# A change to a kernel

A Trainium2 kernel in raw Bass. Each change is traced through the code before it is run; then its result is given, and at the end why.

## The inputs

From the reference program:

~~~python
D_MODEL = 1024
BATCH = 1
SEQ = 512
DEPTH = 1
SSD_HEADDIM = 64
SSD_HEADS = 24
SSD_INNER = SSD_HEADS * SSD_HEADDIM
SSD_GROUPS = 4
SSD_STATE = 128
SSD_CONV = 5
SSD_CHUNK = 128
SSD_BC = 2 * SSD_GROUPS * SSD_STATE
XBC_DIM = SSD_INNER + SSD_BC
S5_GROUP = 16
S5_WIDTH = 768
S5_GROUPS = S5_WIDTH // S5_GROUP
S5_STATE = 64
N_BRANCHES = 2
IN_COLS = SSD_INNER + XBC_DIM + 2 * SSD_HEADS + S5_WIDTH + N_BRANCHES * D_MODEL
SPLITS = (SSD_INNER, SSD_INNER + XBC_DIM, SSD_INNER + XBC_DIM + 2 * SSD_HEADS,
          SSD_INNER + XBC_DIM + 2 * SSD_HEADS + S5_WIDTH)
N_EXPERTS = 16
EXPERT_FF = 2816
CAPACITY_FACTOR = 2
DEEPNORM_ALPHA = (2.0 * DEPTH) ** 0.25
DEEPNORM_BETA = (8.0 * DEPTH) ** -0.25
LN_EPS = 1e-5
RMS_EPS = 1e-5
F32 = jnp.float32
kernel_name = "hybrid_ssd_s5_ec_moe_deepnorm"
~~~

The reference program's inputs, by name, type and shape:

~~~text
x: float32 [1, 512, 1024]
w_in: float32 [1, 1024, 6960]
conv_w: float32 [1, 5, 2560]
conv_b: float32 [1, 2560]
ssd_a_log_f: float32 [1, 24]
ssd_a_log_b: float32 [1, 24]
ssd_dt_bias_f: float32 [1, 24]
ssd_dt_bias_b: float32 [1, 24]
ssd_d: float32 [1, 24]
ssd_norm_g: float32 [1, 1536]
w_out_ssd: float32 [1, 1536, 1024]
s5_a_re_f: float32 [1, 48, 64]
s5_a_im_f: float32 [1, 48, 64]
s5_log_step_f: float32 [1, 48]
s5_a_re_b: float32 [1, 48, 64]
s5_a_im_b: float32 [1, 48, 64]
s5_log_step_b: float32 [1, 48]
s5_b_re: float32 [1, 48, 64, 16]
s5_b_im: float32 [1, 48, 64, 16]
s5_c_re: float32 [1, 48, 16, 64]
s5_c_im: float32 [1, 48, 16, 64]
s5_d: float32 [1, 768]
w_glu_a: float32 [1, 768, 1024]
w_glu_b: float32 [1, 768, 1024]
w_o: float32 [1, 1024, 1024]
ln1_g: float32 [1, 1024]
ln1_b: float32 [1, 1024]
w_router: float32 [1, 1024, 16]
w_e1: float32 [1, 16, 1024, 2816]
w_e3: float32 [1, 16, 1024, 2816]
w_e2: float32 [1, 16, 2816, 1024]
ln2_g: float32 [1, 1024]
ln2_b: float32 [1, 1024]
~~~

## The kernel

This version passes the check below. Parts that the changes do not touch are left out, as marked.

~~~python
from contextlib import ExitStack
import numpy as np
import concourse.bass as bass
from concourse import mybir
F32 = mybir.dt.float32
ALU = mybir.AluOpType
ACT = mybir.ActivationFunctionType
AX = mybir.AxisListType
P = 128
D_MODEL, SEQ = 1024, 512
KT = D_MODEL // P
TT = SEQ // P
HEADS, HEADDIM, GROUPS = 24, 64, 4
HG = HEADS // GROUPS
GI = HG * HEADDIM
INNER = HEADS * HEADDIM
XBC = INNER + 2 * GROUPS * P
CONV = 5
S5_W, S5_K, S5_P = 768, 16, 64
S5_G = S5_W // S5_K
GP = S5_G // 2
# ... lines 22 to 49 left out
class Space:
    def __init__(self, arena, at, end):
        self.arena, self.at, self.end = arena, at, end
    def take(self, *shape, parts=P):
        n = int(np.prod(shape))
        v = self.arena[0:parts, self.at:self.at + n]
        self.at += n
        assert self.at <= self.end, (self.at, self.end)
        if len(shape) > 1:
            names = "abcdef"[:len(shape)]
            v = v.rearrange(f"p ({' '.join(names)}) -> p {' '.join(names)}", **dict(zip(names, shape)))
        return v
# ... lines 62 to 106 left out
def encoder(nc, A, out):
# ... lines 108 to 113 left out
    FIRST_Z = FIRST_XBC + XBC // 512
# ... lines 115 to 119 left out
    FIRST_MIX = FIRST_Z + GROUPS
    NW = 2
# ... lines 122 to 128 left out
    with ExitStack() as ctx:
        WORDS = 57040
        arena = ctx.enter_context(nc.sbuf_tensor("arena", [P, WORDS], F32))
        ps = ctx.enter_context(nc.psum_tensor("ps", [P, 8, 512], F32))
        def sem(name):
            return ctx.enter_context(nc.semaphore(name))
# ... lines 135 to 148 left out
        wring = Space(arena, W0, WORDS).take(NW, KT, 512)
# ... lines 150 to 152 left out
        top = W0 - router_words - S5_W // P * SEQ - INNER // P * SEQ
        H = Space(arena, top, W0)
        yT = H.take(INNER // P, SEQ)
        s5_end = H.at
        ysT = H.take(S5_W // P, SEQ)
        w_r, logit_rows = H.take(2, KT, EXPERTS), H.take(2, EXPERTS)
        uT = ysT
        S = Space(arena, R.at, s5_end)
# ... lines 161 to 172 left out
        small = S.take(31, 2, GP)
# ... lines 174 to 195 left out
        S = Space(arena, R.at, top)
# ... lines 197 to 210 left out
        S = Space(arena, S.at, top)
        dmat, emat, gmat = S.take(2, HG, P), S.take(HG, P), S.take(2, HG, P)
        S = Space(arena, S2.at - 4 * SEQ, top)
        diff_f, diff_b = S.take(HG, P), S.take(HG, P)
        bc_prod = S.take(SEQ)
        cum_rows = S.take(2, 2, HG, P)
        state_bank = (2, 3)
        S = Space(arena, late_at, top)
        small_at = S.at
        mix = S.take(TT, D_MODEL)
        mixT = S.take(2, KT, P)
        mix_end = S.at
        aside_at = S.at
        x_res = S.take(TT, D_MODEL)
        lnrow = S.take(2, D_MODEL)
        h = S.take(TT, D_MODEL)
        stats, mv = S.take(2, 6), S.take(TT, 4)
        hT = S.take(KT, P)
        ring_at = S.at
# ... lines 230 to 236 stand in the diff
        acc = x_res
        ASIDE = 7
        unit_place, unit_behind = ring_places(unit_size, ring_at, WORDS, {ASIDE: aside_at})
        S = Space(arena, small_at, mix_end)
        slot_no = S.take(CAP)
        aff, slotv = S.take(TT, EXPERTS), S.take(TT, EXPERTS)
        S3 = Space(arena, S.at, small_at + D_MODEL)
# ... lines 244 to 249 left out
        over = Space(arena, S3.at, mix_end).take(TT, 2, EXPERTS)
        hid = S.take(FF)
        sel, selg = S.take(TT, 2, CAP), S.take(TT, 2, CAP)
        selgT = S.take(TT, P)
# ... lines 254 to 263 stand in the diff
        var_ready std_ready h_ready xres_loaded ln_loaded hT_ps hT_copied wr_loaded logit_ps max_ready
        rexp_done aff_ready affT_ps late_consts threshold_ready threshold_ps over_ready slot_ps wr_scaled rows_ps
        sel_ready xin_ps xin_copied
# ... lines 267 to 270 left out
        slice_loaded = [sem(f"slice_loaded_{i}") for i in range(NW)]
# ... lines 272 to 276 left out
        for i, (which, p, j) in enumerate(GROUPS_E):
# ... lines 278 to 283 left out
            elif which == 2 and j == BLOCKS - 1:
# ... lines 285 to 292 left out
        def _(sp):
            for c in range(TT):
                sp.dma_start(x_nat[:, c], A["x"][0][P * c:P * c + P]).then_inc(x_loaded[c], 16)
            def released(i):
                if i < FIRST_GATE:
                    return (s.u_ps, U_SLICES[i + 1]) if i < 3 else (s.dt_ps, 1)
                if i < FIRST_XBC:
                    return s.gate_ps, TT * (i - FIRST_GATE + 1)
                if i < FIRST_Z:
# ... lines 302 to 311 stand in the diff
                    if i >= NW:
                        sp.wait_ge(*released(i - NW))
                    src = w_rows[name].rearrange("(k p) n -> p k n", p=P)[:, k0:k0 + nk, c0:c0 + w]
                    sp.dma_start(wring[:, i % NW, 0:nk, 0:w], src).then_inc(slice_loaded[i % NW], 16)
            def toeplitz_blocks(q):
                sp.wait_ge(s.toep_built, q + 1)
                sp.dma_start(toep_dram.rearrange("(g j) w -> j g w", j=2 * S5_K)[:, QB * q:QB * q + QB, :],
                             toep.rearrange("p g i k -> p g (i k)")).then_inc(s.toep_stored, 16)
                sp.wait_ge(s.toep_stored, 16 * (q + 1))
                for b in range(2):
                    for t in range(T):
# ... lines 323 to 325 left out
                        sp.dma_start(M[r0:r0 + S5_K, QB * q:QB * q + QB, b * T * S5_K:(b + 1) * T * S5_K], src).then_inc(s.toep_loaded, 16)
            def y_to_dram(q):
                sp.wait_ge(s.y5_copied, q + 1)
                for b in range(2):
                    for t in range(T):
                        r0 = b * T * S5_K + t * S5_K
                        dst = y_dram.rearrange("(g b k) t c -> b t k g c", b=2, k=S5_K)[b, t, :, QB * q:QB * q + QB, :]
                        sp.dma_start(dst, y5[r0:r0 + S5_K].rearrange("p (g c) -> p g c", g=QB)).then_inc(s.y5_stored, 16)
            slices(0, FIRST_GATE + 1)
            sp.dma_start(w_r[:, 0], A["w_router"][0].rearrange("(k p) e -> p k e", p=P)).then_inc(s.wr_loaded, 16)
            sp.wait_ge(s.u_stored, 16 * (S5_W // P))
            for b in range(2):
                for t in range(T):
                    r0 = b * T * S5_K + t * S5_K
                    sp.dma_start(U[r0:r0 + S5_K], u_dram.rearrange("(g b j) s c -> b s j g c", b=2, j=S5_K)[b, t]).then_inc(s.u_loaded, 16)
            slices(FIRST_GATE + 1, FIRST_GATE + 2)
            sp.wait_ge(s.m_cleared, 1)
# ... lines 343 to 352 left out
            sp.wait_ge(s.y5_stored, 16 * 2 * T * NQ)
            sp.wait_ge(s.g_stored, 16 * GATES)
            sp.wait_ge(s.cum_stored, 16)
            for i in range(GROUPS * TT):
                g, c = divmod(i, TT)
                if i >= 2:
                    sp.wait_ge(s.diff_ready, i - 1)
                rows = cum_dram[:, HEADS * c + HG * g:HEADS * c + HG * g + HG, :].rearrange("d h q -> d (h q)")
                sp.dma_start(cum_rows[:, i % 2].rearrange("p d h q -> p d (h q)"), rows.partition_broadcast(P)).then_inc(cum_loaded[i % 2], 16)
# ... lines 362 to 365 left out
            sp.wait_ge(s.gate_ready, (GROUPS - 1) * TT)
            sp.dma_start(ty5, y_dram.rearrange("(n p) t c -> p n (t c)", p=P)).then_inc(s.yT5_loaded, 16)
            slices(FIRST_MIX + 1, FIRST_MIX + 2)
            sp.wait_ge(s.yt_copied, 3 * GROUPS * TT)
            sp.wait_ge(s.g_stored, 16 * GATES)
            for half in range(2):
                for j in range(2):
                    sp.dma_start(sg[:, half, j], g_dram[2 * half + j]).then_inc(s.sg_loaded, 16)
# ... lines 374 to 379 stand in the diff
            sp.wait_ge(s.mix_ready, 2 * TT)
            for u, n_ in enumerate(unit_size):
                which, p, j = GROUPS_E[u // 2]
                rows = (256 * j, 2) if which < 2 else (BANKS[j][0], BANKS[j][1] // P)
                if u == ASIDE:
                    sp.wait_ge(s.h_ready, TT)
                elif unit_place[u] + n_ > W0 - router_words and unit_behind[u] is None:
                    sp.wait_ge(s.wo_ps, 2 * TT)
                    sp.wait_ge(s.max_ready, TT)
                freed = [v for v in (unit_behind[u], u - LANDINGS) if v is not None and v >= 0]
                if freed:
                    sp.wait_ge(*unit_released[max(freed)])
                if u < 2 * BY_ROWS:
                    for e in range(2):
                        src = w_e[which][2 * p + e][rows[0]:rows[0] + P * rows[1]].rearrange("(p k) d -> k p d", k=rows[1])[u % 2]
                        at = unit_place[u] + FF * e
                        sp.dma_start(arena[:, at:at + FF], src).then_inc(unit_loaded[u % LANDINGS], 16)
                else:
                    src = w_e[which][2 * p + u % 2][rows[0]:rows[0] + P * rows[1]].rearrange("(p k) d -> p (k d)", k=rows[1])
                    sp.dma_start(arena[:, unit_place[u]:unit_place[u] + n_], src).then_inc(unit_loaded[u % LANDINGS], 16)
            for c in range(TT):
                sp.wait_ge(*((s.ln2_ready, c + 1) if c < TT - 1 else (s.ln2_last, 1)))
                sp.dma_start(out[0][P * c:P * c + P], acc[:, c, :]).then_inc(s.out_stored, 16)
            sp.wait_ge(s.out_stored, 16 * TT)
        def state_maps(eng, n, tmp, q):
            if q >= 1:
                eng.wait_ge(s.in_ready, q)
            gs = slice(QB * q, QB * q + QB)
            tmp = [x.rearrange("p (g i k) -> p g i k", g=QB, k=S5_K) for x in tmp]
            for d in range(2):
# ... lines 410 to 420 left out
                else:
                    ins.then_inc(s.w_ready, 1)
                    eng.wait_ge(s.w_ready, q + 1)
                    n.wait()
        @block.gpsimd
        def _(pool):
# ... lines 427 to 529 left out
            pool.wait_ge(s.yT5_loaded, 16)
            for k in range(S5_W // P):
                pool.tensor_copy(ysT[:, k, :].rearrange("p (c s) -> p c s", s=T),
                                 ty5[:, k, :].rearrange("p (s c) -> p c s", s=T)).then_inc(s.ysT_ready, 1)
# ... lines 534 to 540 left out
            for c in range(TT - 1):
                pool.wait_ge(s.ln2_scaled, c + 1)
                pool.tensor_tensor(acc[:, c, :], acc[:, c, :], lnrow[:, 1, :], ALU.add).then_inc(s.ln2_ready, 1)
        @block.scalar
        def _(act):
            n = Steps(act, s.act_step)
            def f(out, in_, func, **kw):
                return act.activation(out, in_, func, **kw)
# ... lines 549 to 564 left out
            for d, side in enumerate("fb"):
                c = slice(d * HEADS, (d + 1) * HEADS)
                act.dma_start(dt_bias[:, c], A["ssd_dt_bias_" + side][0].partition_broadcast(P)).then_inc(s.broadcasts_loaded, 16)
                act.dma_start(a_neg[:, c], A["ssd_a_log_" + side][0].partition_broadcast(P)).then_inc(s.broadcasts_loaded, 16)
            act.dma_start(d_row, A["ssd_d"][0].partition_broadcast(P)).then_inc(s.broadcasts_loaded, 16)
            for r, name in enumerate(("s5_b_re", "s5_b_im")):
# ... lines 571 to 581 stand in the diff
                  ACT.Copy).then_inc(s.u_copied, 1)
                act.wait_ge(s.u_copied, c + 1)
                act.dma_start(u_dram[P * c:P * (c + 1)], uT[:, c, :].rearrange("p (s c) -> p s c", s=T)).then_inc(s.u_stored, 16)
                if c == 3:
                    act.wait_ge(s.rot_angle, 1)
                    f(rot_flat[1], ang, ACT.Sin)
                    f(ang_half, ang, ACT.Sin, scale=0.5).then_inc(s.rot_sin, 1)
            act.wait_ge(s.dt_abs, 1)
            f(w_end[:, :, :], w_end[:, :, :], ACT.Exp, scale=-1.0).then_inc(s.dt_exp, 1)
            act.wait_ge(s.dt_exp, 1)
            f(w_end[:, :, :], w_end[:, :, :], ACT.Ln, bias=ones[:, 0:1]).then_inc(s.dt_ln, 1)
            act.wait_ge(s.broadcasts_loaded, 80)
            f(a_neg, a_neg, ACT.Exp).then_inc(s.dt_ln, 1)
            def input_blocks(q):
                act.wait_ge(s.w_ready, q + 1)
# ... lines 597 to 605 left out
                r.then_inc(s.in_ready, 1)
            def output_blocks(q):
                act.wait_ge(s.v_ready, q + 1)
                if q >= 2:
                    act.wait_ge(s.y5_ps, q - 1)
# ... lines 611 to 615 left out
                r.then_inc(s.bd_ready, 1)
            def gate(t, bank):
                act.wait_ge(s.gate_ps, t + 1)
                if t >= 1:
                    act.wait_ge(s.g_stored, 16 * t)
                f(gstage, ps[:, bank, :], ACT.Sigmoid).then_inc(s.gate_copied, 1)
                act.wait_ge(s.gate_copied, t + 1)
                act.dma_start(g_dram[t // TT, :, t % TT, :], gstage).then_inc(s.g_stored, 16)
            def first_channels(t, bank):
                act.wait_ge(s.gate_ps, t + 1)
                f(xraw0[:, t - GATES, 2:2 + SEQ], ps[:, bank, :], ACT.Copy).then_inc(s.gate_copied, 1)
# ... lines 627 to 638 left out
            H = HEADS
# ... lines 640 to 711 left out
            def z_gate(g, c):
                act.wait_ge(s.z_ps, g * TT + c + 1)
                if g >= 2 and c == 0:
                    act.wait_ge(s.gate_ready, (g - 1) * TT)
                f(zg[g % 2][:, c, :], ps[:, int(g * TT + c == 1), 0:GI], ACT.Silu).then_inc(s.z_silu, 1)
# ... lines 717 to 719 left out
            def dt_matrix(i):
                g, c = divmod(i, TT)
                if i >= 2:
                    act.wait_ge(s.g_ready, i - 1)
# ... lines 724 to 727 left out
            def root(i):
                act.wait_ge(s.gate_ready, i + 1)
                n.link(f(ty[:, 1], ty[:, 3], ACT.Square, accum_out=rms[:, i % 2, 0:1]))
                f(rms[:, i % 2, 1:2], rms[:, i % 2, 0:1], ACT.Sqrt, scale=1.0 / GI, bias=eps_col).then_inc(s.rms_sqrt, 1)
            def y_copied(i):
                g, c = divmod(i, TT)
                act.wait_ge(s.yt_ps, i + 1)
                for j in range(3):
                    f(yT[:, 3 * g + j, P * c:P * c + P], ps[:, 1, P * j:P * (j + 1)], ACT.Copy,
                      scale=norm_g[:, 3 * g + j:3 * g + j + 1]).then_inc(s.yt_copied, 1)
# ... lines 738 to 746 left out
            for i in range(GROUPS * TT):
                g, c = divmod(i, TT)
                if i + 2 < GROUPS * TT:
                    decays(i + 2)
                if i + 3 < GROUPS * TT:
                    dt_matrix(i + 3)
                if i >= 1:
                    y_copied(i - 1)
                root(i)
# ... lines 756 to 769 stand in the diff
                    if c >= 2:
                        act.wait_ge(s.wo_ps, 2 * (c - 1))
                    f(mixT[:, c % 2, 4 * j:4 * j + 4, :].rearrange("p a b -> p (a b)"), ps[:, 2 * j, :], ACT.Copy).then_inc(s.mixT_copied, 1)
# ... lines 773 to 775 left out
            def x_transposed(c):
                for j in range(2):
# ... lines 778 to 780 left out
                    f(hT[:, 4 * j:4 * j + 4, :].rearrange("p a b -> p (a b)"), ps[:, x_bank(c, j), :], ACT.Copy).then_inc(s.hT_copied, 1)
            def exponents(c):
                act.wait_ge(s.max_ready, c + 1)
                f(ex_t[:, c, :], logit[:, c, :], ACT.Exp, scale=-1.0, bias=sm[:, 0, c:c + 1], accum_out=sm[:, 1, c:c + 1]).then_inc(s.rexp_done, 1)
# ... lines 785 to 795 left out
            def token_columns(p):
                for j in range(2):
                    act.wait_ge(s.xin_ps, 2 * p + j + 2)
                    f(xin[:, 4 * j:4 * j + 4, :].rearrange("p a b -> p (a b)"), ps[:, j, :], ACT.Copy).then_inc(s.xin_copied, 1)
            def first_token_columns():
                for i, (bank, k0, k1) in enumerate(((6, 0, 2), (7, 2, 4), (6, 4, KT))):
                    act.wait_ge(s.xin_ps, i + 1)
                    f(xin[:, k0:k1, :].rearrange("p a b -> p (a b)"), ps[:, bank, 0:P * (k1 - k0)], ACT.Copy).then_inc(s.xin_copied, 1)
# ... lines 804 to 807 left out
            def hidden_columns(p, banks):
                for i in banks:
                    c0, w = BANKS[i]
                    act.wait_ge(s.hidT_ps, 6 * p + i + 1)
                    f(hid[:, c0:c0 + w], ps[:, i, 0:w], ACT.Copy).then_inc(s.hidT_copied, 1)
            def expert_rows(p):
                for j in range(2 if p + 1 < PAIRS else 1):
# ... lines 815 to 817 left out
                    f(ye[:, 512 * j:512 * j + 512], ps[:, 6 + j, :], ACT.Copy).then_inc(s.ye_copied, 1)
            first_token_columns()
            for p in range(PAIRS):
                gated(p)
                hidden_columns(p, range(6))
                if p == 0:
                    act.wait_ge(s.up_ps, 12)
                    for i, name in enumerate(("ln2_g", "ln2_b")):
                        act.dma_start(lnrow[:, i, :], A[name][0].partition_broadcast(P)).then_inc(s.ln_loaded, 16)
                act.wait_ge(s.selT_ps, p + 1)
                f(selgT.rearrange("p a b -> p (a b)"), ps[:, 2, :], ACT.Copy).then_inc(s.selT_copied, 1)
# ... lines 829 to 831 left out
            for c in range(TT):
                act.wait_ge(s.ln2_var, c + 1)
                f(mv[:, c, 2:3], mv[:, c, 1:2], ACT.Sqrt, bias=eps_col).then_inc(s.ln2_std, 1)
                if c < TT - 1:
                    act.wait_ge(s.ln2_rows, 2 * c + 2)
                    act.wait_ge(s.ln2_scale, c + 1)
                    f(acc[:, c, :], acc[:, c, :], ACT.Copy, scale=mv[:, c, 3:4]).then_inc(s.ln2_scaled, 1)
        @block.tensor
        def _(pe):
            def mm(out, lhsT, rhs, a, z):
                return pe.matmul(out, lhsT, rhs, start=a, stop=z)
            used = [0]
            def slice_wait():
                i = used[0]
# ... lines 846 to 856 stand in the diff
                pe.wait_ge(x_loaded[c], 16)
                if i >= 2:
                    pe.wait_ge(s.xT_copied, i - 1)
# ... lines 860 to 862 left out
            def parameters_transposed():
                pe.wait_ge(s.params_loaded, 16 * PARAMS)
                pe.wait_ge(s.ls_filled, 1)
# ... lines 866 to 874 left out
            for i in range(S5_W // P):
                if i in U_SLICES:
                    w, i0 = slice_wait(), i
# ... lines 878 to 884 left out
            w = slice_wait()
# ... lines 886 to 888 left out
            r.then_inc(s.dt_ps, 1)
            gate_w = [None]
            def gate(t, bank):
                if t % TT == 0:
                    gate_w[0] = slice_wait()
# ... lines 894 to 896 left out
                r.then_inc(s.gate_ps, 1)
            def first_channels(t, bank):
                if t == GATES:
                    gate_w[0] = slice_wait()
# ... lines 901 to 912 left out
            H = HEADS
# ... lines 914 to 1005 left out
            def z_tile(g, c, w):
                t = g * TT + c
                if t >= 2:
                    pe.wait_ge(s.z_silu, t)
# ... lines 1010 to 1012 left out
            def added_states(g, j):
                for d, c in ((0, j), (1, TT - 1 - j)):
# ... lines 1015 to 1018 left out
                    mm(ps[:, state_bank[d], 0:GI], bn[:, c, P * g:P * g + P], xw[:, d, :], True, True).then_inc(s.st_ps, 1)
            def scores(i):
                g, c = divmod(i, TT)
                if i >= 1:
                    pe.wait_ge(s.g_ready, i)
# ... lines 1024 to 1028 left out
                mm(ps[:, 4, 0:P], bT[:, g, q], cT[:, g, q], True, True).then_inc(s.cb_ps, 1)
            def y_products(i):
                g, c = divmod(i, TT)
                q = slice(P * c, P * c + P)
                pe.wait_ge(s.carried, 6 * (g + 1))
                if i >= 1:
                    pe.wait_ge(s.gate_ready, i)
                if c >= 1:
                    mm(ps[:, 6, 0:GI], cT[:, g, q], st[:, g % 2, 0, c - 1, :], True, True)
                if c < TT - 1:
                    mm(ps[:, 7, 0:GI], cT[:, g, q], st[:, g % 2, 1, c, :], True, True)
                pe.wait_ge(s.g_ready, i + 1)
                for j in range(HG):
                    h0 = GI * g + HEADDIM * j
                    r = mm(ps[:, 5, HEADDIM * j:HEADDIM * j + HEADDIM], gmat[:, i % 2, j, :], xs[:, c, h0:h0 + HEADDIM], True, True)
                r.then_inc(s.yd_ps, 1)
            def y_transposed(i):
                pe.wait_ge(s.yn_ready, i + 1)
                if i >= 1:
                    pe.wait_ge(s.yt_copied, 3 * i)
# ... lines 1049 to 1065 stand in the diff
            pe.wait_ge(s.silu_done, 17)
            pe.wait_ge(s.nat_copied, 16)
            scores(0)
            pe.wait_ge(s.silu_done, 20)
# ... lines 1070 to 1073 left out
            pe.wait_ge(s.z_silu, 2)
            scores(1)
            for i in range(GROUPS * TT):
                g, c = divmod(i, TT)
                y_products(i)
                if i + 2 < GROUPS * TT:
                    scores(i + 2)
                if g + 1 < GROUPS and c < TT - 1:
                    added_states(g + 1, c)
                if i >= 1:
                    y_transposed(i - 1)
                if i + Z_AHEAD < GROUPS * TT:
                    if (i + Z_AHEAD) % TT == 0:
                        w = slice_wait()
                    z_tile(*divmod(i + Z_AHEAD, TT), w)
                else:
# ... lines 1090 to 1115 stand in the diff
                    for k in range(4):
                        kk = 4 * j + k
                        r = pe.transpose(ps[:, 2 * j, P * k:P * k + P], mix[:, c, P * kk:P * kk + P], ident)
                    r.then_inc(s.mixT_ps, 1)
            def out_product(c, between, late):
                pe.wait_ge(s.mixT_copied, 2 * (c + 1))
                if c == 1:
                    pe.wait_ge(s.mix_read, 4 * TT)
                if c >= 2:
                    pe.wait_ge(s.wo_read, 2 * (c - 1))
                for j in range(2):
                    if c == 0:
                        w_o.append(slice_wait())
                    for k in range(KT):
                        r = mm(ps[:, o_bank[c % 2][j], :], mixT[:, c % 2, k, :], w_o[j][:, k, :], k == 0, k == KT - 1)
# ... lines 1131 to 1135 left out
            def x_transposed(c, j):
# ... lines 1137 to 1141 left out
                for k in range(4):
                    kk = 4 * j + k
# ... lines 1144 to 1303 left out
        def _(dve):
            n = Steps(dve, s.dve_step)
            tt, ts, stt = dve.tensor_tensor, dve.tensor_scalar, dve.scalar_tensor_tensor
            def reduce_phase(out, x, k, tmp, ready=None):
                n.link(ts(k, x, 1.0 / TWO_PI, ROUND, ALU.mult, ALU.add))
                n.link(ts(k, k, -ROUND, None, ALU.add))
                n.link(stt(tmp, k, -PI_1, x, ALU.mult, ALU.add))
                n.link(stt(out, k, -PI_2, tmp, ALU.mult, ALU.add))
                n.link(stt(tmp, k, -PI_3, out, ALU.mult, ALU.add))
                r = ts(out, tmp, PI_LIM, -PI_LIM, ALU.min, ALU.max)
                if ready is None:
                    n.link(r)
                else:
                    r.then_inc(ready, 1)
                    dve.wait_ge(ready, 1)
# ... lines 1319 to 1325 left out
            def maps(q):
                gs = slice(QB * q, QB * q + QB)
                if q >= 1:
                    dve.wait_ge(s.v_ready, q)
                if q >= 2:
                    dve.wait_ge(s.toep_ps, q - 1)
                    dve.wait_ge(s.bd_ready, q - 1)
                tv = [x.rearrange("p g c -> p (g c)")[:, 0:QB * 80].rearrange("p (g i k) -> p g i k", g=QB, k=S5_K) for x in (zr, zi, t1, t2)]
                for d in range(2):
# ... lines 1335 to 1346 left out
                    else:
                        ins.then_inc(s.v_ready, 1)
                        n.wait()
                        dve.wait_ge(s.v_ready, q + 1)
# ... lines 1351 to 1358 left out
            r.then_inc(s.ls_filled, 1)
# ... lines 1360 to 1367 left out
            n.done(tt(eye2, ident[0:32, 0:16], ident[0:32, 16:32], ALU.add))
            dve.tensor_copy(par.rearrange("p a b c -> p (a b c)"), ps[:, 4, 0:6 * GP]).then_inc(s.par_ready, 1)
            dve.wait_ge(s.par_ready, 1)
            n.wait()
            n.done(tt(d_diag, first(eye2, GP), last(d_col, S5_K), ALU.mult))
# ... lines 1373 to 1387 stand in the diff
            n.done(tt(v(17), v(16), v(14), ALU.subtract))
            n.done(tt(v(18), v(13), v(5), ALU.mult))
            n.done(tt(v(19), v(13), v(15), ALU.mult))
            tt(v(20), a_re, a_re, ALU.mult)
            n.link(tt(v(21), a_im, a_im, ALU.mult))
            n.link(tt(v(22), v(20), v(21), ALU.add))
# ... lines 1394 to 1396 left out
            cmul(v(25), v(26), v(17), v(18), a_re, v(24), [small[:, 27 + i] for i in range(4)])
# ... lines 1398 to 1401 left out
            tb = [vc.rearrange("p a b c d e -> p (a b c d e)")[:, GP * S5_K * i:GP * S5_K * (i + 1)].rearrange("p (g k) -> p g k", g=GP)
# ... lines 1403 to 1500 left out
            half = CONV // 2
# ... lines 1502 to 1542 left out
            def mixing_matrix(i):
# ... lines 1544 to 1555 left out
                tt(o, o, dmat[:, i % 2], ALU.mult).then_inc(s.g_ready, 1)
# ... lines 1557 to 1571 left out
            for i in range(GROUPS * TT):
# ... lines 1573 to 1588 left out
                for y in terms:
                    n.link(tt(y0, y0, y, ALU.add))
                y = ps[:, 5, 0:GI]
                n.link(tt(y, y, y0, ALU.add))
                dve.wait_ge(s.z_silu, g * TT + c + 1)
                tt(ty[:, 3], y, zg[g % 2][:, c], ALU.mult).then_inc(s.gate_ready, 1)
                if i + 2 < GROUPS * TT:
                    mixing_matrix(i + 2)
                if i + 3 < GROUPS * TT:
                    decay_exponents(i + 3)
# ... lines 1599 to 1623 stand in the diff
                n.wait()
                dve.bn_aggr(mv[:, c, 0:2], stats).then_inc(ready, 1)
            def centred(x, out, c):
                n.link(stt(out, x, mv[:, c, 0:1], lnrow[:, 0, :], ALU.subtract, ALU.mult))
            def normed(out, c):
                return stt(out, out, mv[:, c, 3:4], lnrow[:, 1, :], ALU.mult, ALU.add)
            def residual(c, j):
                dve.wait_ge(s.wo_ps, 2 * c + j + 1)
                stt(x_res[:, c, 512 * j:512 * j + 512], x_res[:, c, 512 * j:512 * j + 512], ALPHA,
                    ps[:, o_bank[c % 2][j], :], ALU.mult, ALU.add).then_inc(s.wo_read, 1)
            def logits(c):
                lg = logit[:, c, :]
                dve.wait_ge(s.logit_ps, c + 1)
                n.link(stt(lg, logit_rows[:, 0, :], mv[:, c, 0:1], ps[:, 5, EXPERTS * c:EXPERTS * c + EXPERTS], ALU.mult, ALU.subtract))
                n.link(stt(lg, lg, mv[:, c, 3:4], logit_rows[:, 1, :], ALU.mult, ALU.subtract))
# ... lines 1639 to 1753 left out
~~~

## The check

Each version is built for the chip and then run in the instruction-level simulator with its race detector on. The run must end, and the outputs must be finite and agree with the reference within bounds. A version can fail by a data race, a semaphore race, a deadlock, NaN or inf, wrong values, a read of memory that it has not written, or a refusal by the build. The simulator fills memory that was never written with NaN and refuses most reads of bytes that still belong to an earlier tile.

## Change 1, to the kernel above

~~~diff
--- before.py
+++ after.py
@@ -230,7 +230,37 @@
         sg = S.take(2, 2, TT, 512)
         sg_u = S.take(TT, 512)
         tmix = S.take(512)
-        m_bank = ((2, 3, 0, 4), (1, 5, 6, 7))
+        m_bank = (2, 3, 0, 4)
+        product_banks = (1, 5, 6, 7, 2, 3, 0, 4)
+        HALF, GK, OK = SEQ // 2, 3, 6
+        S = Space(arena, ring_at + 11640, top)
+        lhs_glu = S.take(4, GK, HALF)
+        rhs_glu = S.take(4, GK, HALF)
+        rhs_out = [S.take(OK, HALF) for _ in range(2)]
+        flat_rest = lambda x, rest: x.rearrange(rest)[:, OK * HALF:OK * HALF + 2 * HALF].rearrange("p (t w) -> p t w", t=2)
+        with_sixth = S.take(2, HALF)
+        with_fifth, one = flat_rest(mixT, "p a k t -> p (a k t)"), flat_rest(lnrow, "p a d -> p (a d)")
+        rhs_out += [lnrow.rearrange("p a d -> p (a d)")[:, 0:OK * HALF].rearrange("p (k t) -> p k t", k=OK),
+                    mixT.rearrange("p a k t -> p (a k t)")[:, 0:OK * HALF].rearrange("p (k t) -> p k t", k=OK)]
+        S = Space(arena, ring_at - TT * D_MODEL - 2 * 6 - TT * 4 - KT * P, ring_at)
+        lhs_out = [S.take(OK, HALF) for _ in range(2)] + [yT[:, 0:OK, HALF:SEQ], S.take(OK, HALF)]
+        terms_at = lambda m, k: 2 * k if m == 1 else 8 + 4 * (m - 1) + k
+        mix_at = lambda m, n: n if m == 0 else TT + 7 * (m - 1) + n
+        sums_at = lambda m, n: 7 * (m - 1) + n
+        mix_slice = lambda m: FIRST_MIX + m + (m > 2)
+        def factors(m):
+            y, nk, w = (yT, OK, [wring[:, (mix_slice(m) + j) % NW, 0:OK] for j in range(2)]) if m % 3 == 2 else (
+                ysT, GK, [wring[:, mix_slice(m) % NW, GK * j:GK * j + GK] for j in range(2)])
+            a = [[y[:, nk * k:nk * k + nk, HALF * r:HALF * r + HALF] for k in range(2)] for r in range(2)]
+            b = [[w[k][:, :, HALF * q:HALF * q + HALF] for q in range(2)] for k in range(2)]
+            return a, b
+        P1, P5, P6, P7, P2, P3, P4 = range(7)
+        def product(m, x):
+            return ps[:, product_banks[(7 * (m - 1) + x) % 8], :].rearrange("p (t w) -> p t w", t=2)
+        def quarter(buf, r, q):
+            return buf[:, 2 * r:2 * r + 2, HALF * q:HALF * q + HALF]
+        quarters = ((1, 1), (0, 0), (0, 1), (1, 0))
+        quarter_product = (P7, P2, P3, P4)
         def x_bank(c, j):
             return 0 if c == TT - 1 and j else 1
         o_bank = ((3, 4), (6, 7))
@@ -254,10 +284,10 @@
         xin = S.take(KT, P)
         ye = hT.rearrange("p a b -> p (a b)")
         names = """b_loaded params_loaded broadcasts_loaded consts_ready xT_ps xT_copied vec_ps u_ps u_copied u_stored u_loaded
-        dt_ps dt_abs dt_exp dt_ln da_ready seg_ps seg_exp ls_filled step_exp lr_ready tanh_done theta_ready
-        sin_done v_ready w_ready rot_angle rot_sin rot_ready gate_ps gate_copied g_stored sg_loaded bd_ready in_ready
+        dt_ps dt_abs dt_exp dt_ln da_ready seg_ps seg_exp ls_filled step_exp exponent_ready tanh_sin_done
+        v_ready w_ready rot_angle rot_sin rot_ready gate_ps gate_copied g_stored sg_loaded bd_ready in_ready
         toep_ps toep_copied toep_built toep_stored toep_loaded wT_ps wT_copied F_ps par_ready conv_tap sel_built
-        tab_ready X_ready y5_ps y5_copied y5_stored yT5_loaded ysT_ready slice_used dve_step act_step
+        tab_ready X_ready y5_ps y5_copied y5_stored yT5_loaded ysT_ready terms_ready quarter_sums one_copied dve_step act_step
         pool_step m_cleared maps_cleared xbc_ps xbc_raw conv_done silu_done nat_ps nat_copied z_ps z_silu
         xw_ready st_ps carried cb_ps diff_min segm_exp diff_ready cum_stored dmat_ready bc_ready g_ready yd_ps gate_ready rms_sqrt
         yn_ready yt_ps yt_copied mix_ps mix_sig mix_read glu_done mix_ready mixT_ps mixT_copied wo_ps wo_read
@@ -302,10 +332,14 @@
                     return (s.xbc_ps, 4 * (i - FIRST_XBC)) if i > FIRST_XBC else (s.gate_ps, FILLS)
                 if i < FIRST_MIX:
                     return s.z_ps, TT * (i - FIRST_Z + 1)
+                if i == FIRST_MIX:
+                    return s.mix_ps, TT
                 half, j = divmod(i - FIRST_MIX, 4)
+                m = 3 * half + min(j, 2)
                 if j == 2:
-                    return s.slice_used, half + 1
-                return s.mix_ps, TT * (3 * half + min(j + 1, 3))
+                    return s.mix_ps, mix_at(m, 4)
+                sp.wait_ge(s.terms_ready, terms_at(m, 4))
+                return s.mix_ps, mix_at(m, 6)
             def slices(i0, i1):
                 for i in range(i0, i1):
                     name, k0, nk, c0, w = SL[i]
@@ -374,6 +408,7 @@
             slices(FIRST_MIX + 2, len(SL))
             sp.wait_ge(s.mix_ps, 1)
             sp.dma_start(x_res, A["x"][0].rearrange("(t p) d -> p t d", p=P)).then_inc(s.xres_loaded, 16)
+            sp.wait_ge(s.mix_ready, TT + 3)
             for i, name in enumerate(("ln1_g", "ln1_b")):
                 sp.dma_start(lnrow[:, i, :], A[name][0].partition_broadcast(P)).then_inc(s.ln_loaded, 16)
             w_e = [A["w_e1"][0], A["w_e3"][0], A["w_e2"][0]]
@@ -571,11 +606,11 @@
                 act.dma_start(b_raw[:, r], A[name][0].rearrange("(g b) p k -> (b p) g k", b=2)).then_inc(s.b_loaded, 16)
             act.wait_ge(s.par_ready, 1)
             f(small[:, 0], par[:, :, 2, :], ACT.Exp).then_inc(s.step_exp, 1)
-            act.wait_ge(s.lr_ready, 1)
-            f(small[:, 3], small[:, 1], ACT.Tanh, scale=0.5).then_inc(s.tanh_done, 1)
-            act.wait_ge(s.theta_ready, 1)
+            act.wait_ge(s.exponent_ready, 1)
+            f(small[:, 3], small[:, 1], ACT.Tanh, scale=0.5).then_inc(s.tanh_sin_done, 1)
+            act.wait_ge(s.exponent_ready, 2)
             f(small[:, 5], small[:, 4], ACT.Sin)
-            f(small[:, 6], small[:, 4], ACT.Sin, scale=0.5).then_inc(s.sin_done, 1)
+            f(small[:, 6], small[:, 4], ACT.Sin, scale=0.5).then_inc(s.tanh_sin_done, 1)
             for c in range(S5_W // P):
                 act.wait_ge(s.u_ps, c + 1)
                 f(uT[:, c, :].rearrange("p (s c) -> p c s", s=T), ps[:, c % 2, :].rearrange("p (c s) -> p c s", s=T),
@@ -756,14 +791,23 @@
                 if i + Z_AHEAD < GROUPS * TT:
                     z_gate(*divmod(i + Z_AHEAD, TT))
             y_copied(GROUPS * TT - 1)
-            for half in range(2):
-                m = 3 * half
-                for c in range(TT):
-                    act.wait_ge(s.mix_ps, TT * m + c + 1)
-                    if half:
-                        act.wait_ge(s.mix_read, TT)
-                        act.wait_ge(s.glu_done, TT)
-                    f(sg_u[:, c, :], ps[:, m_bank[m % 2][c], :], ACT.Sigmoid).then_inc(s.mix_sig, 1)
+            for c in range(TT):
+                act.wait_ge(s.mix_ps, c + 1)
+                f(sg_u[:, c, :], ps[:, m_bank[c], :], ACT.Sigmoid).then_inc(s.mix_sig, 1)
+            def first_product_copied(m):
+                act.wait_ge(s.mix_ps, mix_at(m, 1))
+                if m >= 2:
+                    act.wait_ge(s.quarter_sums, sums_at(m - 1, 5))
+                f(one, product(m, P1), ACT.Copy).then_inc(s.one_copied, 1)
+            for m in range(1, 4):
+                first_product_copied(m)
+            act.wait_ge(s.mix_read, TT)
+            act.wait_ge(s.glu_done, TT)
+            for i, x in enumerate(quarter_product):
+                act.wait_ge(s.quarter_sums, sums_at(3, 4 + i))
+                f(quarter(sg_u, *quarters[i]), product(3, x), ACT.Sigmoid).then_inc(s.mix_sig, 1)
+            for m in range(4, 6):
+                first_product_copied(m)
             def mix_transposed(c):
                 for j in range(2):
                     act.wait_ge(s.mixT_ps, 2 * c + j + 1)
@@ -846,11 +890,6 @@
                 pe.wait_ge(slice_loaded[i % NW], 16 * (i // NW + 1))
                 used[0] += 1
                 return wring[:, i % NW]
-            def before(m, c):
-                sigmoids, products = (0, 3), (1, 2, 4, 5)
-                if m in sigmoids:
-                    return s.mix_sig, sigmoids.index(m) * TT + c + 1
-                return s.mix_read, products.index(m) * TT + c + 1
             pe.wait_ge(s.consts_ready, 7)
             for i in range(2 * TT):
                 c, j = divmod(i, 2)
@@ -1049,17 +1088,49 @@
                 for j in range(3):
                     r = pe.transpose(ps[:, 1, P * j:P * (j + 1)], ty[:, 4, P * j:P * j + P], ident)
                 r.then_inc(s.yt_ps, 1)
-            nk = 6
             mix_w = []
-            def mix_tile(m, half, c, w):
-                lhs, halves = (yT, 2) if m % 3 == 2 else (ysT, 1)
-                for kk in range(nk):
-                    r = mm(ps[:, m_bank[m % 2][c], :], lhs[:, nk * half + kk, P * c:P * c + P], w[:, kk, :],
-                           half == 0 and kk == 0, half == halves - 1 and kk == nk - 1)
-                if half == halves - 1:
-                    r.then_inc(s.mix_ps, 1)
-                elif c == TT - 1:
-                    r.then_inc(s.slice_used, 1)
+            def mix_tile(c, w):
+                for kk in range(2 * GK):
+                    r = mm(ps[:, m_bank[c], :], ysT[:, kk, P * c:P * c + P], w[:, kk, :], kk == 0, kk == 2 * GK - 1)
+                r.then_inc(s.mix_ps, 1)
+            def taken(m, i):
+                if m == 0:
+                    return s.mix_sig, i + 1
+                return (s.mix_sig, TT + i + 1) if m == 3 else (s.mix_read, TT * (1, 2, 4, 5).index(m) + i + 1)
+            def mix_product(m, x, lhs, rhs):
+                n = lhs.shape[1]
+                for t in range(2):
+                    for k in range(n):
+                        r = mm(product(m, x)[:, t, :], lhs[:, k, P * t:P * t + P], rhs[:, k, :], k == 0, k == n - 1)
+                r.then_inc(s.mix_ps, 1)
+            def mix_products(m):
+                a, b = factors(m)
+                sa, tb = (lhs_out, rhs_out) if m % 3 == 2 else ([lhs_glu[:, j] for j in range(4)], [rhs_glu[:, j] for j in range(4)])
+                slice_wait()
+                if m >= 2:
+                    pe.wait_ge(*taken(max(m - 2, 0), 3))
+                mix_product(m, P1, a[0][0], b[0][0])
+                pe.wait_ge(s.terms_ready, terms_at(m, 1))
+                if m >= 2:
+                    pe.wait_ge(s.one_copied, m - 1)
+                mix_product(m, P5, sa[0], tb[0])
+                pe.wait_ge(s.terms_ready, terms_at(m, 2))
+                if m >= 2:
+                    pe.wait_ge(s.quarter_sums, sums_at(m - 1, 2))
+                mix_product(m, P6, sa[1], tb[1])
+                pe.wait_ge(s.terms_ready, terms_at(m, 3))
+                mix_product(m, P7, sa[2], tb[2])
+                if m % 3 == 2:
+                    slice_wait()
+                pe.wait_ge(*taken(m - 1, 0))
+                mix_product(m, P2, a[0][1], b[1][0])
+                pe.wait_ge(*taken(m - 1, 1))
+                if m == 1:
+                    pe.wait_ge(s.terms_ready, 7)
+                mix_product(m, P3, sa[3], b[1][1])
+                pe.wait_ge(s.terms_ready, terms_at(m, 4))
+                pe.wait_ge(*taken(m - 1, 2))
+                mix_product(m, P4, a[1][1], tb[3])
             w = slice_wait()
             pe.wait_ge(s.xbc_raw, 16)
             z_tile(0, 0, w)
@@ -1090,26 +1161,21 @@
                     if c == TT - 2:
                         pe.wait_ge(s.ysT_ready, S5_W // P)
                         mix_w.append(slice_wait())
-                    mix_tile(0, 0, c - (TT - 2), mix_w[0])
-            for m in range(6):
-                if m == 0:
-                    pe.wait_ge(s.z_silu, GROUPS * TT)
-                    pe.wait_ge(s.g_ready, GROUPS * TT)
-                if m == 1:
-                    y_transposed(GROUPS * TT - 1)
-                    pe.wait_ge(s.yt_copied, 3 * GROUPS * TT)
-                    pe.wait_ge(s.gate_ready, GROUPS * TT)
-                for half in range(2 if m % 3 == 2 else 1):
-                    w = slice_wait() if m else mix_w[0]
-                    for c in range(0 if m else 2, TT):
-                        if half == 0 and m >= 2:
-                            pe.wait_ge(*before(m - 2, c))
-                        mix_tile(m, half, c, w)
+                    mix_tile(c - (TT - 2), mix_w[0])
+            pe.wait_ge(s.z_silu, GROUPS * TT)
+            pe.wait_ge(s.g_ready, GROUPS * TT)
+            for c in range(2, TT):
+                mix_tile(c, mix_w[0])
+            y_transposed(GROUPS * TT - 1)
+            pe.wait_ge(s.yt_copied, 3 * GROUPS * TT)
+            pe.wait_ge(s.gate_ready, GROUPS * TT)
+            for m in range(1, 6):
+                mix_products(m)
             w_o = []
             def mix_transposed(c):
-                pe.wait_ge(s.mix_ready, TT + c + 1)
+                pe.wait_ge(s.mix_ready, TT + (3 if c < 2 else 4))
                 if c == 0:
-                    pe.wait_ge(*before(4, TT - 1))
+                    pe.wait_ge(s.one_copied, 5)
                 else:
                     pe.wait_ge(s.mixT_copied, 2 * c)
                 for j in range(2):
@@ -1373,15 +1439,15 @@
             a_re, a_im = par[:, :, 0, :], par[:, :, 1, :]
             v = lambda i: small[:, i]
             dve.wait_ge(s.step_exp, 1)
-            tt(v(1), a_re, v(0), ALU.mult).then_inc(s.lr_ready, 1)
+            tt(v(1), a_re, v(0), ALU.mult).then_inc(s.exponent_ready, 1)
             n.link(tt(v(2), a_im, v(0), ALU.mult))
-            reduce_phase(v(4), v(2), v(7), v(8), s.theta_ready)
-            dve.wait_ge(s.tanh_done, 1)
+            reduce_phase(v(4), v(2), v(7), v(8), s.exponent_ready)
+            dve.wait_ge(s.tanh_sin_done, 1)
             n.link(ts(v(10), v(3), -1.0, 1.0, ALU.mult, ALU.add))
             n.link(dve.reciprocal(v(11), v(10)))
             n.link(stt(v(12), v(3), 2.0, v(11), ALU.mult, ALU.mult))
             n.link(ts(v(13), v(12), 1.0, None, ALU.add))
-            dve.wait_ge(s.sin_done, 1)
+            dve.wait_ge(s.tanh_sin_done, 2)
             n.link(stt(v(14), v(6), 2.0, v(6), ALU.mult, ALU.mult))
             n.link(ts(v(15), v(14), -1.0, 1.0, ALU.mult, ALU.add))
             n.link(tt(v(16), v(12), v(15), ALU.mult))
@@ -1599,25 +1665,88 @@
                 if more:
                     carry(g + 1, c)
             normalized(GROUPS * TT - 1)
-            dve.wait_ge(s.sg_loaded, 64)
-            for hf in range(2):
-                cs = slice(512 * hf, 512 * hf + 512)
-                for c in range(TT):
-                    o = mix[:, c, cs]
-                    dve.wait_ge(s.mix_ps, TT * (3 * hf + 1) + c + 1)
-                    dve.wait_ge(s.mix_sig, TT * hf + c + 1)
-                    tt(o, ps[:, m_bank[(3 * hf + 1) % 2][c], :], sg_u[:, c, :], ALU.mult).then_inc(s.mix_read, 1)
-                    dve.wait_ge(s.mix_read, 2 * TT * hf + c + 1)
-                    tt(o, o, sg[:, hf, 1, c, :], ALU.mult).then_inc(s.glu_done, 1)
-                for c in range(TT):
-                    o = mix[:, c, cs]
-                    dve.wait_ge(s.mix_ps, TT * (3 * hf + 2) + c + 1)
-                    if hf or c:
-                        dve.wait_ge(s.mix_ready, TT * hf + c)
-                    tt(tmix, ps[:, m_bank[(3 * hf + 2) % 2][c], :], sg[:, hf, 0, c, :], ALU.mult).then_inc(s.mix_read, 1)
-                    dve.wait_ge(s.mix_read, TT * (2 * hf + 1) + c + 1)
-                    dve.wait_ge(s.glu_done, TT * hf + c + 1)
-                    tt(o, o, tmix, ALU.add).then_inc(s.mix_ready, 1)
+            def lhs_term(m, k):
+                (a11, a12), (a21, a22) = factors(m)[0]
+                t = lhs_out if m % 3 == 2 else [lhs_glu[:, j] for j in range(4)]
+                x, y, op = ((a21, a22, ALU.add), (t[0], a11, ALU.subtract), (a11, a21, ALU.subtract), (a12, t[1], ALU.subtract))[k]
+                if k:
+                    dve.wait_ge(s.terms_ready, 2 * k if m == 1 else 8 + k)
+                tt(t[k], x, y, op).then_inc(s.terms_ready, 1)
+            def rhs_term(m, k):
+                (b11, b12), (b21, b22) = factors(m)[1]
+                t = rhs_out if m % 3 == 2 else [rhs_glu[:, j] for j in range(4)]
+                x, y = ((b12, b11), (b22, t[0]), (b22, b12), (b21, t[1]))[k]
+                i = mix_slice(m) + (1 if m % 3 == 2 and k else 0)
+                dve.wait_ge(slice_loaded[i % NW], 16 * (i // NW + 1))
+                if k:
+                    dve.wait_ge(s.terms_ready, terms_at(m, k))
+                tt(t[k], x, y, ALU.subtract).then_inc(s.terms_ready, 1)
+            def first_sums(m):
+                dve.wait_ge(s.one_copied, m)
+                dve.wait_ge(s.mix_ps, mix_at(m, 1 + P6))
+                tt(with_sixth, one, product(m, P6), ALU.add).then_inc(s.quarter_sums, 1)
+                dve.wait_ge(s.quarter_sums, sums_at(m, 1))
+                tt(with_fifth, with_sixth, product(m, P5), ALU.add).then_inc(s.quarter_sums, 1)
+                dve.wait_ge(s.mix_ps, mix_at(m, 1 + P7))
+                dve.wait_ge(s.quarter_sums, sums_at(m, 2))
+                tt(with_sixth, with_sixth, product(m, P7), ALU.add).then_inc(s.quarter_sums, 1)
+                dve.wait_ge(s.quarter_sums, sums_at(m, 3))
+                tt(product(m, P7), product(m, P7), with_fifth, ALU.add).then_inc(s.quarter_sums, 1)
+                dve.wait_ge(s.quarter_sums, sums_at(m, 4))
+            def last_sum(m, i):
+                x = quarter_product[i]
+                dve.wait_ge(s.mix_ps, mix_at(m, 1 + x))
+                tt(product(m, x), product(m, x), (one, with_fifth, with_sixth)[i - 1], ALU.add).then_inc(s.quarter_sums, 1)
+                dve.wait_ge(s.quarter_sums, sums_at(m, 4 + i))
+            def taken(m, i):
+                if m % 3 == 0:
+                    return
+                hf, o = m // 3, quarter(mix[:, :, 512 * (m // 3):512 * (m // 3) + 512], *quarters[i])
+                y = product(m, quarter_product[i])
+                if m % 3 == 1:
+                    dve.wait_ge(s.mix_sig, TT if not hf else TT + i + 1)
+                    tt(o, y, quarter(sg_u, *quarters[i]), ALU.mult).then_inc(s.mix_read, 1)
+                    dve.wait_ge(s.mix_read, 2 * TT * hf + i + 1)
+                    tt(o, o, quarter(sg[:, hf, 1], *quarters[i]), ALU.mult).then_inc(s.glu_done, 1)
+                else:
+                    if hf or i:
+                        dve.wait_ge(s.mix_ready, TT * hf + i)
+                    t = tmix.rearrange("p (t w) -> p t w", t=2)
+                    tt(t, y, quarter(sg[:, hf, 0], *quarters[i]), ALU.mult).then_inc(s.mix_read, 1)
+                    dve.wait_ge(s.mix_read, TT * (2 * hf + 1) + i + 1)
+                    dve.wait_ge(s.glu_done, TT * hf + i + 1)
+                    tt(o, o, t, ALU.add).then_inc(s.mix_ready, 1)
+            dve.wait_ge(s.ysT_ready, S5_W // P)
+            for k in range(4):
+                lhs_term(1, k)
+                rhs_term(1, k)
+            dve.wait_ge(s.yt_copied, 3 * GROUPS * TT)
+            for k in range(4):
+                lhs_term(2, k)
+            for m in range(1, 6):
+                first_sums(m)
+                if m == 1:
+                    dve.wait_ge(s.sg_loaded, 64)
+                taken(m, 0)
+                last_sum(m, 1)
+                taken(m, 1)
+                if m in (1, 4):
+                    rhs_term(m + 1, 0)
+                if m == 3:
+                    for k in range(3):
+                        rhs_term(4, k)
+                last_sum(m, 2)
+                taken(m, 2)
+                if m == 2:
+                    for k in range(4):
+                        rhs_term(3, k)
+                last_sum(m, 3)
+                taken(m, 3)
+                if m in (1, 4):
+                    for k in range(1, 4):
+                        rhs_term(m + 1, k)
+                if m == 3:
+                    rhs_term(4, 3)
             def moments(x, c, ready):
                 for j in range(2):
                     n.done(dve.bn_stats(stats[:, j, :], x[:, 512 * j:512 * j + 512]))
~~~

### Trace

1. The diff, in order.
- Memory: `m_bank` shrinks to one tuple; `product_banks` is new; `lhs_glu`, `rhs_glu`, `rhs_out` and `with_sixth` start at `ring_at + 11640`; `with_fifth`, `one` and two `rhs_out` entries reuse `mixT`/`lnrow`; `lhs_out` reuses `h`…`hT` and part of `yT`.
- Semaphores: five names out, five in.
- SP: `released` is rewritten; the `lnrow` load waits for `mix_ready` TT+3.
- ACT: the setup semaphores merge; P1 is copied to `one`; m=3 sigmoids go by quarter.
- PE: seven half-size products per m=1..5; `mix_transposed` waits change.
- DVE: terms, sums and quarter consumers replace the row-tile loop.

2. Algebra. S1=A21+A22, S2=S1-A11, S3=A11-A21, S4=A12-S2. T1=B12-B11, T2=B22-T1, T3=B22-B12, T4=B21-T2. Products: A11B11, S1T1, S2T2, S3T3, A12B21, S4B22, A22T4. `with_sixth`=P1+P6, `with_fifth` adds P5, then `with_sixth` adds P7, and P7+`with_fifth` is C22. P2+`one`=C11, P3+`with_fifth`=C12, P4+`with_sixth`=C21. `quarters` = (1,1),(0,0),(0,1),(1,0) matches `quarter_product`. The values are right and stay fp32.

3. Does the second `start` in a bank damage the first group? `mix_product` finishes t=0 (columns 0:256) before t=1 (256:512). The Trainium skill's PSUM page says that `first_mm` clears bits, not data, so the finished half stays.

4. Banks, with index 7(m-1)+x mod 8 into (1,5,6,7,2,3,0,4), order P1,P5,P6,P7,P2,P3,P4:
- m=1: 1,5,6,7,2,3,0
- m=2: 4,1,5,6,7,2,3
- m=3: 0,4,1,5,6,7,2
- m=4: 3,0,4,1,5,6,7
- m=5: 2,3,0,4,1,5,6

Each bank's previous owner lies eight products back. P1 of m follows P4 of m-2: `taken(max(m-2,0),3)`; at m=2 that is `mix_sig` 4, bank 4 of tile c=3. P5 follows the previous P1: `one_copied` m-1. P6 follows the previous P5: `sums_at(m-1,2)`, which also covers the previous P6 for P7. P2, P3, P4 follow the previous P7, P2, P3: `taken(m-1,0..2)`. At m=1 these are `mix_sig` 1,2,3 for banks 2,3,0. Every reuse is held.

5. Term counts. m=1 interleaves lhs and rhs: 8 increments. PE waits 2,4,6, then 7 for S4 and 8 for T4. `lhs_term(2,k)` gives 9..12 and waits 8+k. Rhs terms give 13..16, 17..20, 21..24, 25..28, equal to `terms_at`. S3 of m=2 overwrites A21 after S1 has been waited for; m=5 reuses the terms and never reads A21.

6. Are terms overwritten under the PE? `rhs_term(3,*)` comes after `last_sum(2,2)`, which waits for m=2 products, behind all of m=1. `rhs_term(4,0..2)` comes after P7 of m=3 was waited for; `rhs_term(4,3)` comes after P4. m=5 rewrites `rhs_out` long after m=2. The TensorE page states that MATMULs complete in program order, so these waits suffice.

7. Slices. m=1 slot: `terms_ready` 8 and `mix_ps` 4+6=10, when P3, the last user of B22, is done. m=2 first slot holds B11 and B12; T3 is its last reader, and `mix_at(2,4)` is P7, which itself waited for T3. Second slot: terms 16 and `mix_ps` 17. For m=3, 4 and 5 the same formulas give terms 20, 24, 28, and `mix_slice` gives offsets 4, 5, 6.

8. Deadlock? `rhs_term(2,0)` needs FIRST_MIX+2, released at `mix_ps` 4. `rhs_term(2,1)` needs +3, released by P3 of m=1. `rhs_term(3,*)` needs +4, released by P7 of m=2; P3 was already waited for. `rhs_term(4,0)` needs +5, released at `mix_ps` 17. +6 needs m=3's P3, +7 m=4's P3, both already reached by DVE. ACT copies P1 of m=3 before waiting for quarter sums 18..21, so `first_sums(3)` proceeds; P1 of m=4 is copied after m=3's sigmoids, which nothing in m=4's start blocks. No cycle forms.

9. Sums. `one` is rewritten by ACT after `sums_at(m-1,5)`, the C11 sum that reads it last. `with_fifth` and `with_sixth` are rewritten behind DVE's own waits. `sg_u` is rewritten after `mix_read` 4 and `glu_done` 4. m=1 waits for all four `mix_sig`, needed because a quarter spans two row tiles; m=4 waits for 5+i. `mix_read` totals 16, matching `4 * TT`. Each add has one PSUM input and one SBUF input, which is legal.

10. Tail. `mix_transposed(c)` for c<2 needs quarters i=1,2: `mix_ready` TT+3; later c needs TT+4. Its banks 0 and 2 held P6 and P1 of m=5: P6 was summed before TT+3, P1 is covered by `one_copied` 5. Output banks 3 and 4 held P5 and P7, both consumed by then; bank 6 held P4, guarded by `mix_read` 16. The `lnrow` DMA at TT+3 comes after P7 read T3 and after the last read of `one`. ACT's `mixT` write follows a transpose issued behind P4's read of T4, and `with_fifth` was last read before TT+3.

11. Merged setup semaphores. `reduce_phase(..., s.exponent_ready)` ends with `dve.wait_ge(ready, 1)`, already met by the `v(1)` increment. Does DVE then use v(4) too soon? Its next lines use v(3), v(10)..v(13); ACT reads v(4) only at count 2, and DVE then waits for `tanh_sin_done` 2. The weakened wait covers no unprotected read in the printed lines. Both increments come from one FIFO engine, so count 1 is always the first.

12. Space. `lhs_out` uses 3·1536=4608 of the 5148 words from `h`. `sg`, `sg_u`, `tmix` end at `ring_at`+10752, below 11640. The new block is 3072+3072+3072+512=9728 words, ending at `ring_at`+21368. top = 48848-288-3072-6144 = 39344, but `late_at` is left out, so neither the assert nor overlap with the early `ty[:, 4]` can be computed. DVE writes `lhs_glu` before its `yt_copied` 48 wait, while `y_transposed(15)` may still read `ty[:, 4]`. That placement stays open; writes to `yT` and `lhs_out` do wait for 48.

13. Weighing: counts, banks, slots and algebra all close. The riskiest new access is the in-place S3 over `yT`, closed by `dve.wait_ge(s.yt_copied, 3 * GROUPS * TT)` and the `terms_ready` wait. The remaining doubts are the unseen placement of the `lhs_glu` block and the weak wait of step 11. The forecast is a pass.

Verdict before the run: it passes the check (chance of passing: 77 in 100).

### Result

The version passed the check. It also gave the right result on a Trainium2 chip.

## Why change 1 passed

A near version failed with a data race:

~~~text
RaceCondition: Single-core race (core 0)
WRITE(arena) without proper synchronization with prior op READ(arena) which is PE instruction #1567, but this WRITE is only synchronized with PE instructions through #1560. The current op is SDMA packets on HWDGE queue of SP (qSPDynamicHW) engines 0,1,2,3,4,5,6,7,8,9,10,11,12,13,14,15 (#164 on engine 0).
Prior Instruction I-4424 :  PE Matmult out=[dt.float32@ps_set+3328:[[4096, 128], [1, 256]]] in=[dt.float32@arena_set+10369:[[57040, 128], [1, 256]], dt.float32@arena_set+42800:[[57040, 128], [1, 128]]] start_tensor_calc=True stop_tensor_calc=False tile_size=(128, 128) tile_position=(0, 0) 
[cut]
~~~

From that version to this one:

~~~diff
--- before.py
+++ after.py
@@ -241,6 +241,6 @@
         with_sixth = S.take(2, HALF)
         with_fifth, one = flat_rest(mixT, "p a k t -> p (a k t)"), flat_rest(lnrow, "p a d -> p (a d)")
-        rhs_out += [mixT.rearrange("p a k t -> p (a k t)")[:, 0:OK * HALF].rearrange("p (k t) -> p k t", k=OK),
-                    lnrow.rearrange("p a d -> p (a d)")[:, 0:OK * HALF].rearrange("p (k t) -> p k t", k=OK)]
+        rhs_out += [lnrow.rearrange("p a d -> p (a d)")[:, 0:OK * HALF].rearrange("p (k t) -> p k t", k=OK),
+                    mixT.rearrange("p a k t -> p (a k t)")[:, 0:OK * HALF].rearrange("p (k t) -> p k t", k=OK)]
         S = Space(arena, ring_at - TT * D_MODEL - 2 * 6 - TT * 4 - KT * P, ring_at)
         lhs_out = [S.take(OK, HALF) for _ in range(2)] + [yT[:, 0:OK, HALF:SEQ], S.take(OK, HALF)]
~~~

The tightest place is the reload of `lnrow`, which m=5 still uses as scratch. SP loads it after `sp.wait_ge(s.mix_ready, TT + 3)`. DVE reaches that count after consuming P3, while P4 may still run. The buffer in `lnrow` must therefore have no reader in P4. `rhs_out += [lnrow...` makes it T3, read by P7, two products before P3. T4 lies in `mixT`, which ACT rewrites only after `mixT_ps`, from transposes that PE issues after P4. The TensorE page states that MATMULs finish in program order.

The near version swapped the two, so P4 read T4 from `lnrow`. Its message fits exactly:
- Output word 3328 is bank 6, column 256, which is P4 of m=5, second half.
- Stationary word 42800 is 39344 + 3072 + 256 + 128, in A22.
- The DMA is ordered through #1560. Six matmuls of the first half put the next half's first at #1567, so #1560 ends P3.

The message names no tile, but the first two points fix the matmul as P4 of m=5 at k=0, whose moving operand is `tb[3]`, and the near version's `rhs_out` puts that at the start of `lnrow`, word 10369. The deciding rule, from code and message, is that the reload must be ordered after every matmul reading those bytes. The near version on a chip: not run.

The trace in hindsight. The forecast was right. Step 10 decided it: "`lnrow` DMA at TT+3 comes after P7 read T3 and after the last read of `one`", with `mixT` protected behind P4's read of T4. 

Step 12 rested on the left-out `late_at`. Since word 10369 is the start of `lnrow`, `ring_at` is 10369 + 2048 + 5148 = 17565, and the block runs from 29205 to 38933, 411 words below 39344. The simulator pass settles the assert and shows no race with `ty[:, 4]` there. It also shows none from the weak `reduce_phase` wait of step 11. The chip run gave the right result, which does not prove either ordering in general.

To carry over. When scratch factors borrow a buffer that a DMA later reloads, match each factor's last matmul with the exact count the reload waits for. If the wait stops one product short, only factors whose last read comes earlier may sit there.
